# Conditioned block: two gated FFNs around a softmax-attention and mLSTM mixer

A Trainium2 kernel in Tile, and a series of changes to it. Each change is traced through the code, then its result is given.

The kernel runs a gated FFN, a mixer of eight softmax-attention heads and four mLSTM heads, and a second gated FFN over 256 tokens of width 2048. Weights stream in by DMA, most are split into a high and a low part, and each product of split weights is three matmuls into PSUM tiles of tag `mm` (five buffers); the mixer's small products use tag `aux` (three buffers). Mixer work is written as Python generators in the list `side`. After each weight chunk `step` calls `advance(NP)`, which steps generators from the front of the list until `NP` of them return something other than `True`. Names in `done`, tested by `wait` and `until`, fix the order in which the code writes tiles that share a tag's slots.

## The inputs

The reference program's inputs, by name, type and shape:

~~~text
x: float32 [1, 256, 2048]
c: float32 [1, 2048]
w_ada: float32 [1, 2048, 18432]
b_ada: float32 [1, 18432]
ffn1_w_in: float32 [1, 2048, 11264]
ffn1_w_out: float32 [1, 5632, 2048]
ln1_g: float32 [1, 2048]
ln1_b: float32 [1, 2048]
w_in: float32 [1, 2048, 6160]
fox_f_bias: float32 [1, 8]
mlstm_conv_w: float32 [1, 4, 1024]
mlstm_conv_b: float32 [1, 1024]
mlstm_i_bias: float32 [1, 4]
mlstm_f_bias: float32 [1, 4]
mlstm_norm_g: float32 [1, 1024]
w_out: float32 [1, 2048, 2048]
ln2_g: float32 [1, 2048]
ln2_b: float32 [1, 2048]
ffn2_w_in: float32 [1, 2048, 11264]
ffn2_w_out: float32 [1, 5632, 2048]
ln3_g: float32 [1, 2048]
ln3_b: float32 [1, 2048]
~~~

## The kernel

This version passes the check below. Parts that the changes do not touch are left out, as marked.

~~~python
from contextlib import ExitStack, contextmanager
import concourse.bass as bass
import concourse.tile as tile
from concourse import mybir
from concourse._compat import with_exitstack
F32 = mybir.dt.float32
F32R = mybir.dt.float32r
AF = mybir.ActivationFunctionType
ALU = mybir.AluOpType
AX = mybir.AxisListType
PSUM = bass.MemoryType.PSUM
P = 128
T = 256
D = 2048
KD = D // P
DFF = 5632
KF = DFF // P
ALPHA = 2.0 ** 0.25
EPS = 1e-5
NFH = 8
NMH = 4
MV = 256
C_FQ, C_FK, C_FV = 0, 1024, 2048
C_MQ, C_MK, C_MV, C_MO = 3080, 3592, 4104, 5136
QK_SCALE = 128.0 ** -0.5
NEG = -1.0e30
# ... lines 27 to 34 left out
):
    nc = tc.nc
    V, S, G_, PE, SP = nc.vector, nc.scalar, nc.gpsimd, nc.tensor, nc.sync
    cst = ctx.enter_context(tc.tile_pool(name="cst", bufs=1))
    wp = ctx.enter_context(tc.tile_pool(name="wp", bufs=1))
    def gap(pool, nbytes, name):
        pool.tile([P, nbytes // 4], F32, tag=name, name=name)
    wp.tile([P, 4, 520], F32, tag="raw", bufs=3, name="raw_place")
    gap(wp, 320, "gap_hi")
    wp.tile([P, 1024], F32R, tag="hi", bufs=6, name="hi_place")
    wp.tile([P, 10], F32, tag="sums", bufs=4, name="sums_place")
    wp.tile([P, 2, 3], F32, tag="nm", bufs=4, name="nm_place")
    wp.tile([P, 1024], F32R, tag="lo", bufs=6, name="lo_place")
    ap = ctx.enter_context(tc.tile_pool(name="ap", bufs=1))
    sm = ctx.enter_context(tc.tile_pool(name="sm", bufs=2))
    pm = ctx.enter_context(tc.tile_pool(name="pm", bufs=5, space=PSUM))
    pa = ctx.enter_context(tc.tile_pool(name="pa", bufs=3, space=PSUM))
    def mm_tile(name):
        return pm.tile([P, 512], F32, tag="mm", name=name)
    def aux_tile(name):
        return pa.tile([P, 512], F32, tag="aux", name=name)
    ident = cst.tile([P, P], F32, name="ident")
# ... lines 57 to 59 left out
    tri = ap.tile([P, 2 * P], F32, tag="ahi", name="tri")
# ... lines 61 to 63 left out
    trir = cst.tile([P, 2 * P], F32R, name="trir")
# ... lines 65 to 67 left out
    crow = ap.tile([KD, P], F32, tag="alo", name="crow")
    SP.dma_start(crow, c[0].rearrange("(k p) -> k p", p=P))
    res = cst.tile([P, 2, D], F32, name="res")
    for a in range(2):
        SP.dma_start(res[:, a, :], x[0, a * P:(a + 1) * P, :])
    csil = cst.tile([P, KD], F32, name="csil")
# ... lines 74 to 76 left out
    bcol = cst.tile([P, 9, KD], F32, name="bcol")
    mhalf = cst.tile([P, 8], F32, name="mhalf")
    G_.memset(mhalf, -0.5)
    def load_bcol():
        brow = ap.tile([72, 2, P], F32, tag="ahi", name="brow")
        SP.dma_start(brow, b_ada[0].rearrange("(h r p) -> r h p", h=2, p=P))
        bps = aux_tile("bps")
        for i in range(2):
            PE.transpose(bps[:, i * 72:(i + 1) * 72], brow[:, i, :], ident[:72, :72])
        V.tensor_copy(bcol.rearrange("p v k -> p (v k)"), bps[:, :144])
        for v in (1, 4, 7):
            V.tensor_scalar_add(bcol[:, v, :], bcol[:, v, :], 1.0)
    gbias = cst.tile([P, 16], F32, name="gbias")
    hcol = cst.tile([P, 8, 6], F32, name="hcol")
    def load_mixer_smalls():
        hrow = ap.tile([6, 1024], F32, tag="acc", name="hrow")
# ... lines 93 to 106 left out
    def pinned():
        with ExitStack() as s:
            for i in pin.values():
                s.enter_context(tc.issue_after(i))
            yield
    def split(src, hi, lo):
        S.copy(hi, src)
        return V.tensor_tensor(out=lo, in0=src, in1=hi.bitcast(F32), op=ALU.subtract)
    scsh = cst.tile([P, 9, KD], F32, name="scsh")
    gate = cst.tile([P, D], F32, name="gate")
    def pair_cols(v, j):
        return w_ada[0, :, v * D:(v + 2) * D].rearrange("k (v n) -> k v n", v=2)[:, :, j * 512:(j + 1) * 512]
    def ada_acc(acc, raw, k):
        if k == 0:
            V.tensor_scalar_mul(acc, raw, csil[:, k:k + 1])
        else:
            V.scalar_tensor_tensor(out=acc, in0=raw, scalar=csil[:, k:k + 1], in1=acc,
                                   op0=ALU.mult, op1=ALU.add)
    def ada_split(acc, tag):
        ahi = ap.tile([P, 512], F32R, tag="ahi", name=f"ahi{tag}")
        alo = ap.tile([P, 512], F32R, tag="alo", name=f"alo{tag}")
        split(acc, ahi, alo)
        return ahi, alo
    def ada_sum(parts, tag):
        bc = aux_tile(f"bc{tag}")
        for i in range(2):
            PE.matmul(bc, onesr, parts[i], start=i == 0, stop=i == 1)
        return bc
    def ada_pair(v, js):
        for j in js:
            src = pair_cols(v, j)
            acc = ap.tile([P, 2, 512], F32, tag="acc", name=f"acc{v}_{j}")
            for k in range(KD):
                raw = ap.tile([P, 2, 512], F32, tag="araw", bufs=2, name=f"ar{v}_{j}_{k}")
# ... lines 141 to 143 left out
            for i in range(2):
# ... lines 145 to 148 left out
                dg = ap.tile([P, 4, P], F32, tag="alo", name=f"dg{v}_{j}_{i}")
# ... lines 150 to 154 left out
    def ada_gate(v, s):
        for j in range(2):
            c0 = v * D + j * 1024
            acc = ap.tile([P, 1024], F32, tag="acc", name=f"acc{v}_{j}")
            for k in range(KD):
                raw = ap.tile([P, 1024], F32, tag="araw", bufs=2, name=f"ar{v}_{j}_{k}")
# ... lines 161 to 175 left out
    PAUSE = 1
    def ada_queue(*parts):
        def gen():
            for p in parts:
                yield from p
                parts_done[0] += 1
                yield PAUSE
        ada_left["g"] = gen()
    parts_done = [0]
    owed = [0]
    def pump(n):
        owed[0] += n
        while owed[0] >= 1:
            with pinned():
                got = next(ada_left["g"], 0)
            if got is PAUSE:
                break
            owed[0] -= 1
    def need(n):
        while parts_done[0] < n and next(ada_left["g"], 0) != 0:
            owed[0] = 0
    def rsqrt(dst, vv):
        n = vv.shape[-1]
        gap(sm, n * 4, f"rq{n}")
        G_.tensor_tensor(out=dst, in0=vv, in1=mhalf[:, :n], op=ALU.pow)
    def together(*gens):
        gens = list(gens)
        while gens:
            gens = [g for g in gens if next(g, 0) is None]
    def row_std(mv, rs, st):
        V.bn_aggr(mv, st)
        yield
        V.tensor_scalar_add(mv[:, 1:2], mv[:, 1:2], EPS)
        yield
        rsqrt(rs, mv[:, 1:2])
        yield
    def small(n, tag, name):
        return (wp if tag == "sums" else sm).tile([P, n], F32, tag=tag, bufs=4, name=name)
    def stat_tile(tag):
        return sm.tile([P, 4, 6], F32, tag="st", bufs=6, name=f"st_{tag}")
    seq = [0]
    def ntag():
        seq[0] += 1
        return str(seq[0])
    def modulate_both(v, j, rs, xT):
        xf = npool.tile([P, 4, T], F32, tag="xf", name=f"xf{ntag()}")
# ... lines 222 to 242 left out
    def modulate_tile(v, a, k0, nk, rs, xT, xs=None, on_v=False):
        ts_ = slice(a * P, (a + 1) * P)
        n = npool.tile([P, nk * P], F32, tag="n", bufs=2, name=f"n_{ntag()}")
# ... lines 246 to 255 left out
        xf = npool.tile([P, nk, P], F32, tag="xf" if xs is None else "xe", bufs=2 if xs is None else 6,
# ... lines 257 to 272 left out
    def new_xT(tag):
        return (xp.tile([P, KD, T], F32R, name=f"xhi_{tag}"), xp.tile([P, KD, T], F32R, name=f"xlo_{tag}"))
    def load_w(src, nk, w, name, by_parts=False, behind=None, into=None):
        raw = wp.tile([P, nk, w], F32, tag="raw", bufs=3, name=f"raw_{name}")
# ... lines 277 to 280 left out
        for q in range(nk // h):
# ... lines 282 to 293 left out
            hi = wp.tile([P, h, w], F32R, tag="hi", bufs=6, name=f"hi_{name}{q}")
            lo = wp.tile([P, h, w], F32R, tag="lo", bufs=6, name=f"lo_{name}{q}")
# ... lines 296 to 301 left out
    def mm3(o, ah, al, bh, bl, start, stop):
        PE.matmul(o, ah, bh, start=start, stop=False)
        PE.matmul(o, ah, bl, start=False, stop=False)
        PE.matmul(o, al, bh, start=False, stop=stop)
    def cols_form_a(src, c0, outs, xT, name, npump, halves=(0, 1)):
        xhi, xlo = xT
        for kh in halves:
            for k8, hi, lo in load_w(src[kh * 1024:(kh + 1) * 1024, c0:c0 + 256], 8, 256, f"{name}_{kh}"):
                k = kh * 8 + k8
                for f in range(2):
                    fs = slice(f * P, (f + 1) * P)
                    mm3(outs[f], hi[:, fs], lo[:, fs], xhi[:, k, :], xlo[:, k, :],
                        k == 8 * halves[0], k == 8 * halves[-1] + 7)
            npump()
    def ffn_in(w, xT, hT, j0, tag, npump):
        for j in range(j0, DFF // 256):
            ps = [mm_tile(f"gu_{tag}{j}_{f}") for f in range(2)]
            for gu in range(2):
                last = gu and j == DFF // 256 - 1
                cols_form_a(w, gu * DFF + j * 256, [p[:, gu * T:(gu + 1) * T] for p in ps], xT,
                            f"{tag}i{j}_{gu}", (lambda: None) if last else npump)
            for f in range(2):
                sg = sm.tile([P, T], F32, tag="sg", bufs=2, name=f"sg_{tag}{j}_{f}")
                S.activation(sg, ps[f][:, :T], AF.Silu)
                pin["h"] = V.tensor_tensor(out=hT[:, 2 * j + f, :], in0=sg, in1=ps[f][:, T:], op=ALU.mult).ins
        for _ in range(2):
            npump()
    def out_proj(w, rows, nk, tag, npump, finish, before=None, turned=False, spare=None):
        st = [stat_tile(f"{tag}{a}") for a in range(2)]
        nheld = 4 if spare else 3
        col = 0
        late = []
        def catch_up(n):
            while n and late:
                if next(late[0], 0) == 0:
                    late.pop(0)
                else:
                    n -= 1
        for width in (1024, 512, 512):
            nb, kn = width // 512, 2048 // width
            nu = nk // kn
            us = list(range(nu))
            if turned:
                us = us[nu // 2:] + us[nu // 4:nu // 2] + us[:nu // 4]
            ps = {(a, b): mm_tile(f"o_{tag}{col}{a}{b}") for b in range(nb) for a in range(2)}
            lastg = col + width == D
            held = []
            def products(a, args):
                ts_ = slice(a * P, (a + 1) * P)
                for k, hh, hl, hi, lo in args:
                    for b in range(nb):
                        mm3(ps[a, b], hh[:, ts_], hl[:, ts_], hi[:, b * 512:(b + 1) * 512],
                            lo[:, b * 512:(b + 1) * 512], k == us[0] * kn, k == us[-1] * kn + kn - 1)
# ... lines 355 to 389 left out
            if lastg:
                catch_up(99)
                finish(lambda a: products(a, held), add_up, st)
            else:
                col += width
    def ln_params(g, b, tag):
        lg = lnp.tile([P, D], F32, tag="lg", name=f"lg_{tag}")
        lb = lnp.tile([P, D], F32, tag="lb", name=f"lb_{tag}")
        SP.dma_start(lg, g.to_broadcast([P, D]))
        SP.dma_start(lb, b.to_broadcast([P, D]))
        return lg, lb
# ... lines 401 to 440 left out
    def boundary(add_up, st, lgb, v, tag, xT, entry, nk, raws):
# ... lines 442 to 446 left out
        def w_hi():
            k = len(ws)
            hi = wp.tile([P, 1024], F32R, tag="hi", bufs=6, name=f"hi_{tag}e{k}")
            S.copy(hi, raws[k // 2][:, k % 2, :])
            ws.append((k, hi, wp.tile([P, 1024], F32R, tag="lo", bufs=6, name=f"lo_{tag}e{k}")))
        def w_lo(k):
            V.tensor_tensor(out=ws[k][2], in0=raws[k // 2][:, k % 2, :], in1=ws[k][1].bitcast(F32), op=ALU.subtract)
# ... lines 454 to 526 left out
            def first(a, j):
                r = res[:, a, j * 1024:(j + 1) * 1024]
                V.scalar_tensor_tensor(out=r, in0=r, scalar=mv[a][:, 0:1], in1=lgb[0][:, j * 1024:(j + 1) * 1024],
                                       op0=ALU.subtract, op1=ALU.mult)
            def second(a, c0, c1):
                r = res[:, a, c0:c1]
                V.scalar_tensor_tensor(out=r, in0=r, scalar=rs[a], in1=lgb[1][:, c0:c1], op0=ALU.mult, op1=ALU.add)
                SP.dma_start(out[0, a * P:(a + 1) * P, c0:c1], r)
# ... lines 535 to 547 left out
        def split_products(a, k, hi, lo, start, stop):
            ts_ = slice(a * P, (a + 1) * P)
            for b in range(2):
                bs = slice(b * 512, (b + 1) * 512)
                mm3(ps[a, b], xT[0][:, k, ts_], xT[1][:, k, ts_], hi[:, bs], lo[:, bs], start, stop)
# ... lines 553 to 566 left out
    def entry_of(load, got, u0, u1):
        for u in range(u0, u1):
            got[u] = []
            for item in load(u):
                got[u].append(item)
                yield
    R_F, R_IN, R_OUT, R_MX, R_A, R_B = 1.25, 1.2, 1, 1.42, 1.05, .6
    NP = 2
    right = dict(side="right")
    def at(rate):
        return lambda: pump(rate)
    NE = 24
    class Rows:
        def __init__(self, early, late):
            self.parts = early, late
        def __getitem__(self, key):
            p, f, t = key
            a, b = (f.start, f.stop) if isinstance(f, slice) else (f, f + 1)
            assert b <= NE or a >= NE
            r = self.parts[a >= NE][p, a % NE if a < NE else a - NE:b if b <= NE else b - NE, t]
            return r if isinstance(f, slice) else r[:, 0, :]
    hp = tc.alloc_tile_pool(name="hp1", bufs=1)
    h_late = hp.tile([P, KF - NE, T], F32, name="hT1b")
    h0 = [hp.tile([P, 2, T], F32R, name=f"h0_{i}") for i in range(2)]
    hp_early = tc.alloc_tile_pool(name="hp1e", bufs=1)
    hT = Rows(hp_early.tile([P, NE, T], F32, name="hT1a"), h_late)
    ep = tc.alloc_tile_pool(name="ep1", bufs=1)
    xp = tc.alloc_tile_pool(name="xp1", bufs=1, **right)
    npool = tc.alloc_tile_pool(name="np1", bufs=1, **right)
    xT = new_xT("f1")
    W1 = ffn1_w_in[0]
    def first_columns(j, acc, mb, ws, shifts=None):
        cps = aux_tile(f"cp{j}"), mm_tile(f"cq{j}")
        def column(q):
            cp = cps[q % 2][:, q:q + 2]
            qs = slice(q * P, (q + 1) * P)
            for v in range(2):
                if shifts is None:
                    PE.matmul(cp[:, v:v + 1], acc[:, v, qs], ones[:, 0:1], start=True, stop=True)
                elif v:
                    PE.matmul(cp[:, 1:2], acc[:, qs], ones[:, 0:1], start=True, stop=True)
                else:
                    PE.matmul(cp[:, 0:1], shifts[:, qs], ones[0:1, 0:1], start=True, stop=True)
            k = 4 * j + q
            V.tensor_tensor(out=scsh[:, 0:2, k:k + 1], in0=cp.unsqueeze(2), in1=bcol[:, 0:2, k:k + 1], op=ALU.add)
# ... lines 612 to 623 left out
    def first_ada0(ws):
# ... lines 625 to 627 left out
        shifts = ap.tile([P, 2, 512], F32, tag="acc", name="shifts")[0:1, 0, :]
        spots = [hT[:, 4 * i:4 * i + 4, :].rearrange("p f t -> p (f t)") for i in range(KF // 4)] + [gate[:, 1024:]]
        spots = [r.rearrange("p (v n) -> p v n", v=2) for r in spots]
        for k in range(KD):
            if k in (12, 13):
                raw = ap.tile([P, 2, 512], F32, tag="araw", bufs=2, name=f"ar0_0_{k}")
            elif k == 14:
                next(ws)
                raw = ep.tile([P, 2, 512], F32, tag="aw", name=f"ar0_0_{k}")
# ... lines 637 to 654 left out
    def first_ada(j):
        src = pair_cols(0, j)
        if j % 2:
            acc = ap.tile([P, 2, 512], F32, tag="acc", name=f"acc0_{j}")
        else:
            acc = gate[:, :1024].rearrange("p (v n) -> p v n", v=2)
        for k in range(KD):
            where, tag, n = (ep, "aw", 1) if k % 3 == 2 else (ap, "araw", 2)
            raw = where.tile([P, 2, 512], F32, tag=tag, bufs=n, name=f"ar0_{j}_{k}")
# ... lines 664 to 677 left out
    NS = 12
    def first_part(f0, f1):
        if f0 < KF:
            return hT[:, f0:f1, :]
        return gate[:, 1024 + (f0 - KF) * T:1024 + (f1 - KF) * T].rearrange("p (f t) -> p f t", t=T)
    def first_w(j, i):
        c0 = (i % 2) * DFF + i // 2 * 512
        for k, hi, lo in load_w(W1[j * 512:(j + 1) * 512, c0:c0 + 512], 4, 512, f"s{j}_{i}",
                                not i + j):
            yield 4 * j + k, hi, lo
    def first_in(j, i, ws):
# ... lines 689 to 697 left out
        for b, ps in enumerate(pss):
# ... lines 699 to 704 left out
            if j == 3 and gu:
                for f in range(f0, f0 + 2):
                    sg = sm.tile([P, T], F32, tag="sg", bufs=2, name=f"sgs{f}")
# ... lines 708 to 710 left out
    def ws_halves():
        it = first_w(0, 0)
        for _ in range(2):
            ws.extend(next(it) for _ in range(2))
            yield
# ... lines 716 to 751 left out
    lnp = tc.alloc_tile_pool(name="ln1", bufs=1, **right)
    lgb = ln_params(ln1_g, ln1_b, "1")
    for t in ("hhi", "hlo"):
        lnp.tile([P, 2, T], F32R, tag=t, bufs=6, name=f"{t}_place")
    gap(lnp, 320, "gap_h")
    need(1)
    W = w_in[0]
    def mo_raw(u):
        raw = wp.tile([P, 2, 1024], F32, tag="raw", bufs=3, name=f"raw_mo{u}")
        SP.dma_start(raw, W[u * 256:(u + 1) * 256, C_MO:C_MO + 1024].rearrange("(k p) n -> p k n", p=P))
        return raw
    def mo_load(u):
        for k, hi, lo in load_w(W[u * 256:(u + 1) * 256, C_MO:C_MO + 1024], 2, 1024, f"mo_{u}", u == 3):
            yield 2 * u + k, hi, lo
    ent = {}
    def finish1(products, add_up, st):
        need(2)
        products(0)
        products(1)
        ent["dead"].release()
        hp.release()
        ent["xp"] = tc.alloc_tile_pool(name="xp2", bufs=1)
        gap(ent["xp"], 544, "gap_x")
        ent["np"] = tc.alloc_tile_pool(name="np2", bufs=1)
        ent["f"] = (add_up, st)
    def h_rows(k):
        if first:
            hhi, hlo = first.pop()
        else:
            hhi = lnp.tile([P, 2, T], F32R, tag="hhi", bufs=6, name=f"hh{ntag()}")
            hlo = lnp.tile([P, 2, T], F32R, tag="hlo", bufs=6, name=f"hl{ntag()}")
        split(hT[:, k:k + 2, :], hhi, hlo)
        return [(hhi[:, q, :], hlo[:, q, :]) for q in range(2)]
    first = [h0]
    def dead_rows():
        hp_early.release()
        ent["dead"] = dp = tc.alloc_tile_pool(name="dead", bufs=1)
        his, los = ([dp.tile([P, 2, 512], F32R, name=f"d{x}{q}") for q in range(2)] for x in ("hi", "lo"))
        for i in range(2):
            first.append([dp.tile([P, 2, T], F32R, name=f"d{x}{i}") for x in ("hh", "hl")])
        return [(his[q], [los[q]]) for q in range(2)]
    out_proj(ffn1_w_out[0], h_rows, KF, "f1", at(R_OUT), finish1, spare=dead_rows)
    xp, npool = ent["xp"], ent["np"]
    xT = new_xT("mx")
    raws = [mo_raw(u) for u in range(3)]
    mow = {}
    fence, _, xs, ws = boundary(*ent["f"], lgb, 3, "1", xT, entry_of(mo_load, mow, 3, 6), KD, raws)
    lnp.release()
    def sigmoid_table():
        q = sm.tile([P, 1], F32, tag="rq1", name="rq_table")
        tc.keep_in_program_order(S.activation(q, mhalf[:, :1], AF.Sigmoid))
# ... lines 803 to 807 left out
    mx = tc.alloc_tile_pool(name="mx", bufs=1, **right)
    yF = mx.tile([P, NFH, T], F32, tag="yF", name="yF")
    def m_tile(name, dt=F32):
        return mx.tile([P, 2, MV + 2], dt, tag="m", bufs=9, name=name)
    yM = [m_tile(f"yM{h}") for h in range(NMH)]
    og = [m_tile(f"og{h}") for h in range(NMH)]
    mask2 = mx.tile([P, 2 * P], F32, name="mask2")
    G_.memset(mask2, 0.0)
    G_.affine_select(out=mask2[:, P:], in_=mask2[:, P:], compare_op=ALU.is_ge, fill=NEG, base=0,
                     pattern=[[-1, P]], channel_multiplier=1)
    side = []
    done = set()
    def advance(n):
        for g in list(side):
            if n == 0:
                break
            got = next(g, 0)
            if got == 0:
                side.remove(g)
            n -= got is not True
    def until(names):
        while not done.issuperset(names):
            advance(NP)
    def step():
        pump(R_MX)
        advance(NP)
    def wait(names):
        while not done.issuperset(names):
            yield True
    emptied = [None]
    def cols_form_b(c0, col, ws, use, name):
        ps = {(a, b): mm_tile(f"b_{name}{col}{a}{b}") for b in range(len(ws)) for a in range(2)}
        cb = [sum(ws[:b]) for b in range(len(ws) + 1)]
        for u in range(4):
            for k4, hi, lo in load_w(W[u * 512:(u + 1) * 512, c0 + col:c0 + col + cb[-1]], 4, cb[-1],
                                     f"{name}{col}_{u}", behind=emptied[0] if u else None):
                k = u * 4 + k4
                for a in range(2):
                    ts_ = slice(a * P, (a + 1) * P)
                    for b in range(len(ws)):
                        bs = slice(cb[b], cb[b + 1])
                        mm3(ps[a, b][:, :ws[b]], xhi[:, k, ts_], xlo[:, k, ts_], hi[:, bs], lo[:, bs],
                            k == 0, k == KD - 1)
            step()
        for b in range(len(ws)):
            for a in range(2):
                emptied[0] = use(col + cb[b], a, ps[a, b], ws[b]).ins
    def log_sigmoid(dst, src):
        ab = sm.tile([P, 2, 12], F32, tag="ab", bufs=1, name="ab")
        V.scalar_tensor_tensor(out=ab, in0=src, scalar=-1.0, in1=src, op0=ALU.mult, op1=ALU.max)
        S.activation(ab, ab, AF.Exp, scale=-1.0)
        S.activation(ab, ab, AF.Ln, bias=1.0)
        V.tensor_scalar_min(dst, src, 0.0)
        V.tensor_tensor(out=dst, in0=dst, in1=ab, op=ALU.subtract)
    def cumsum_col(dst, lf, n, tag):
        ps = aux_tile(f"cc_{tag}")
        PE.matmul(ps[:, 0:n], triu1[:, :P], lf[:, 0, :], start=True, stop=True)
        PE.matmul(ps[:, n:2 * n], ones, lf[:, 0, :], start=True, stop=False)
        PE.matmul(ps[:, n:2 * n], triu1[:, :P], lf[:, 1, :], start=False, stop=True)
        V.tensor_copy(dst, ps[:, :2 * n].rearrange("p (a n) -> p a n", a=2))
    def form_a_four(c0, name, before_last=lambda: None):
        ps = [mm_tile(f"pr_{name}{i}") for i in range(2)]
        for u in range(4):
            if u == 3:
                before_last()
            for k4, hi, lo in load_w(W[u * 512:(u + 1) * 512, c0:c0 + 512], 4, 512, f"{name}{u}"):
                k = 4 * u + k4
                for f in range(4):
                    fs = slice(f * P, (f + 1) * P)
                    mm3(ps[f // 2][:, f % 2 * T:(f % 2 + 1) * T], hi[:, fs], lo[:, fs], xhi[:, k, :], xlo[:, k, :],
                        k + f % 2 == 0, k + f % 2 == KD)
            step()
        return [ps[f // 2][:, f % 2 * T:(f % 2 + 1) * T] for f in range(4)]
    gz = mx.tile([P, 2, 16], F32, name="gz")
    def use_fv(col, a, ps, w):
        wv = min(w, 1024 - col)
        out_ = S.copy(yF[:, col // P:(col + wv) // P, a * P:(a + 1) * P],
                      ps[:, :wv].rearrange("p (h n) -> p h n", n=P))
        if wv < w:
            out_ = S.copy(gz[:, a, 0:8], ps[:, wv:w])
            V.tensor_tensor(out=gz[:, a, 0:8], in0=gz[:, a, 0:8], in1=gbias[:, 0:8], op=ALU.add)
        return out_
    lg = mx.tile([P, 2, 12], F32, name="lg")
    ccol = mx.tile([P, 2, 12], F32, name="ccol")
    fcol, mcol = ccol[:, :, 0:8], ccol[:, :, 8:12]
    LO = 32
    nfrow = mx.tile([P, T], F32R, name="nfrow")
    ng = mx.tile([P, T], F32R, name="ng")
    lg2 = mx.tile([P, 2, LO + 8], F32, name="lg2")
    acol = mx.tile([P, 2, LO + 4], F32, name="acol")
    for t in (nfrow.bitcast(F32), ng.bitcast(F32), lg2, acol):
        G_.memset(t, 0.0)
    rowsel = mx.tile([P, 8], F32R, name="rowsel")
    V.tensor_tensor(out=rowsel, in0=ident[:, :8], in1=ident[:, LO:LO + 8], op=ALU.add)
    def sel(h):
        return rowsel[:, h:h + 1].to_broadcast([P, P])
    def earlier(h, n):
        n = (h - 4) % 8 - n
        return [(n + 4) % 8] if n >= 0 else []
    def fox_head(qs, h):
        yield from wait(["gates"] + [f"turned{e}" for e in earlier(h, 3)])
        lps = aux_tile(f"lps{h}")
        s = mx.tile([P, 3 * P], F32, tag="s", bufs=3, name=f"s{h}")
        nm = wp.tile([P, 2, 3], F32, tag="nm", bufs=4, name=f"nm{h}")
        for qt in range(2):
            cs = slice(qt * P, P + qt * T)
            nk = P * (qt + 1)
            PE.matmul(lps[:, cs], qs[:, 0, qt * P:(qt + 1) * P], qs[:, 1, :nk], start=True, stop=False)
            PE.matmul(lps[:, cs], sel(h), nfrow[:, :nk], start=False, stop=True)
        cols = [slice(0, P), slice(P, 3 * P)]
        with tc.manual_schedule(engines={mybir.EngineType.DVE}):
            for qt, cs in enumerate(cols):
                V.scalar_tensor_tensor(out=s[:, cs], in0=lps[:, cs], scalar=fcol[:, qt, h:h + 1],
                                       in1=mask2[:, T - P * (qt + 1):], op0=ALU.add, op1=ALU.add)
            for qt, cs in enumerate(cols):
                V.tensor_reduce(out=nm[:, qt, 0:1], in_=s[:, cs], axis=AX.X, op=ALU.max, negate=True)
        for qt, cs in enumerate(cols):
            S.activation(s[:, cs], s[:, cs], AF.Exp, bias=nm[:, qt, 0:1], accum_out=nm[:, qt, 1:2])
        for qt, cs in enumerate(cols):
            V.reciprocal(nm[:, qt, 2:3], nm[:, qt, 1:2])
            S.mul(s[:, cs], s[:, cs], nm[:, qt, 2:3])
        done.add(f"qs{h}")
        yield
        yield True
        yield from wait([f"row{e}" for e in earlier(h, 2)])
        tps = aux_tile(f"ptp{h}")
        for i in range(3):
            PE.transpose(tps[:, i * P:(i + 1) * P], s[:, i * P:(i + 1) * P], ident)
        if h in (2, 3):
            pT = mx.tile([P, 2, T + 4], F32, tag="u", bufs=2, name=f"pT{h}").rearrange("p a t -> p (a t)")
        else:
            pT = mx.tile([P, 3 * P], F32, tag="pT", bufs=2, name=f"pT{h}")
        S.copy(pT[:, :3 * P], tps[:, :3 * P])
        done.add(f"turned{h}")
        yield
        if h < 4:
            yield from wait(["fv0"])
        yps = aux_tile(f"yps{h}")
        PE.matmul(yps[:, :T], yF[:, h, :P], pT[:, :T], start=True, stop=False)
        PE.matmul(yps[:, P:T], yF[:, h, P:], pT[:, T:3 * P], start=False, stop=True)
        S.copy(yF[:, h, :], yps[:, :T])
        done.add(f"row{h}")
        yield
    for h in range(NMH):
        V.memset(yM[h][:, :, MV:], 1.0)
    def use_mv(col, a, ps, w):
        wv = min(w, 1024 - col)
        for i in range(0, wv, MV):
            out_ = S.copy(yM[(col + i) // MV][:, a, :MV], ps[:, i:i + MV])
        if wv < w:
            S.copy(gz[:, a, 12:16], ps[:, wv:wv + 4])
            out_ = S.copy(gz[:, a, 8:12], ps[:, wv + 4:w])
            V.tensor_tensor(out=gz[:, a, 8:12], in0=gz[:, a, 8:12], in1=gbias[:, 12:16], op=ALU.add)
            V.tensor_tensor(out=gz[:, a, 12:16], in0=gz[:, a, 12:16], in1=gbias[:, 8:12], op=ALU.add)
        return out_
    nacol = mx.tile([P, 2, 4], F32, name="nacol")
    em = mx.tile([P, 2, 4], F32, name="em")
    gp = [mx.tile([LO + 4, P + T], F32, name=f"gp{i}") for i in range(2)]
    def gates():
        log_sigmoid(lg, gz[:, :, 0:12])
        yield
        cumsum_col(ccol, lg, 12, "g")
        for i in (0, LO):
            V.tensor_copy(lg2[:, :, i:i + 8], lg[:, :, 0:8])
        ps = aux_tile("frow")
        PE.matmul(ps[:LO + 8, :T], lg2[:, 0, :], triu1, start=True, stop=False)
        PE.matmul(ps[:LO + 8, P:T], lg2[:, 1, :], triu1[:, :P], start=False, stop=True)
        S.mul(nfrow[:LO + 8], ps[:LO + 8, :T], -1.0)
        low = nfrow[LO:LO + 8]
        V.scalar_tensor_tensor(out=low, in0=ps[LO:LO + 8, :T], scalar=-1.0, in1=low.bitcast(F32),
                               op0=ALU.mult, op1=ALU.subtract)
        for i in (0, LO):
            V.tensor_tensor(out=acol[:, :, i:i + 4], in0=gz[:, :, 12:16], in1=mcol, op=ALU.subtract)
# ... lines 981 to 988 left out
        for i in range(8):
            sh = 1 << i
            V.tensor_tensor(out=gp[(i + 1) % 2][:, P:], in0=gp[i % 2][:, P:],
                            in1=gp[i % 2][:, P - sh:P + T - sh], op=ALU.max)
        S.copy(ng[:LO + 4], gp[0][:, P:])
        low = ng[LO:LO + 4]
        V.tensor_tensor(out=low, in0=gp[0][LO:, P:], in1=low.bitcast(F32), op=ALU.subtract)
        for _ in range(4):
            yield
        gps = aux_tile("gps")
        for a in range(2):
            PE.transpose(gps[:, a * 4:(a + 1) * 4], gp[0][:4, P + a * P:P + (a + 1) * P], ident[:4, :4])
        V.tensor_tensor(out=em, in0=mcol, in1=gps[:, :8].rearrange("p (a n) -> p a n", a=2), op=ALU.add)
        S.activation(em, em, AF.Exp, scale=-1.0)
        done.add("gates")
        yield
    def conv_part(us, os_, i):
        for h, o in enumerate(os_):
            hc = hcol[:, 4 * i + h, :]
            u, y = us[h // 2][:, h % 2, :], o[:, i, :]
            S.activation(y, u[:, 4:4 + T], AF.Identity, bias=hc[:, 4:5], scale=hc[:, 3:4])
            for jj in range(3):
                V.scalar_tensor_tensor(out=y, in0=u[:, 1 + jj:1 + jj + T], scalar=hc[:, jj:jj + 1], in1=y,
                                       op0=ALU.mult, op1=ALU.add)
            if h % 2:
                yield
        for o in os_:
            S.activation(o[:, i, :], o[:, i, :], AF.Silu)
            if i:
                S.mul(o[:, 1, :], o[:, 1, :], QK_SCALE)
        if i:
            q = sm.tile([P, 1], F32, tag="rq1", name="rq_exp")
            S.activation(q, os_[3][:, 1, 0:1], AF.Exp, scale=0.0)
        done.add(f"conv{i}")
        yield
    ss = mx.tile([P, 2, NMH], F32, name="ss")
    def hm(h):
        return yM[h][:, :, :MV]
    def mlstm_head(o, h):
        yield from wait(["gates", "conv1"] + [f"head{h - 2}"] * (h > 1) + [f"o{h - 1}"] * (h % 2))
        if h % 2:
            yield True
        qm, km = o[:, 0, :], o[:, 1, :]
        gb = aux_tile(f"gb{h}")
        sps = [aux_tile(f"sps{h}")[:, :T], gb[:, T:T + P]]
        dm = mx.tile([P, T + P], F32, tag="dm", bufs=2, name=f"dm{h}")
        PE.matmul(gb[:, :T], sel(h), ng, start=True, stop=True)
        for i in range(2):
            PE.matmul(sps[i], km[:, i * P:(i + 1) * P], qm[:, i * P:], start=True, stop=True)
        for i in range(2):
            d = dm[:, i * T:T + i * P]
            S.activation(d, gb[:, i * P:T], AF.Relu, bias=nacol[:, i, h:h + 1])
            S.activation(d, d, AF.Exp, scale=-1.0)
            V.tensor_tensor(out=d[:, :P], in0=d[:, :P], in1=triu1[:, :P], op=ALU.mult)
            V.tensor_tensor(out=d, in0=sps[i], in1=d, op=ALU.mult)
        done.add(f"o{h}")
        yield
        yield True
        nps = [aux_tile(f"nps{h}{tt}") for tt in range(2)]
        for tt in range(2):
            PE.matmul(nps[tt][:, :MV + 1], dm[:, tt * P:(tt + 1) * P], yM[h][:, 0, :MV + 1],
                      start=True, stop=tt == 0)
        PE.matmul(nps[1][:, :MV + 1], dm[:, T:], yM[h][:, 1, :MV + 1], start=False, stop=True)
        for tt in range(2):
            dn = sm.tile([P, 2], F32, tag="dn", bufs=4, name=f"dn{h}{tt}")
            V.scalar_tensor_tensor(out=dn[:, 0:1], in0=nps[tt][:, MV:MV + 1], scalar=-1.0, in1=em[:, tt, h:h + 1],
                                   op0=ALU.mult, op1=ALU.max)
            V.tensor_tensor(out=dn[:, 0:1], in0=nps[tt][:, MV:MV + 1], in1=dn[:, 0:1], op=ALU.max)
            V.reciprocal(dn[:, 1:2], dn[:, 0:1])
            S.mul(hm(h)[:, tt, :], nps[tt][:, :MV], dn[:, 1:2])
            S.activation(nps[tt][:, :MV], hm(h)[:, tt, :], AF.Square, accum_out=ss[:, tt, h:h + 1])
        done.add(f"head{h}")
        yield
    rr = mx.tile([P, 8], F32, name="rr")
    def mlstm_rms():
        yield from wait([f"head{h}" for h in range(NMH)])
        V.tensor_scalar(out=ss, in0=ss, scalar1=1.0 / MV, scalar2=EPS, op0=ALU.mult, op1=ALU.add)
        rsqrt(rr, ss.rearrange("p a n -> p (a n)"))
        done.add("rms")
        yield
    m_parts = {}
    def mlstm_out(h):
        yield from wait(["rms"])
        for tt in range(2):
            o = og[h][:, tt, :MV]
            V.scalar_tensor_tensor(out=o, in0=hm(h)[:, tt, :], scalar=rr[:, tt * 4 + h:tt * 4 + h + 1],
                                   in1=o, op0=ALU.mult, op1=ALU.mult)
        yield
        yp = aux_tile(f"ytp{h}")
        for tt in range(2):
            for b in range(2):
                PE.transpose(yp[:, b * T + tt * P:b * T + (tt + 1) * P],
                             og[h][:, tt, b * P:(b + 1) * P], ident)
        his, los = (m_tile(f"y{i}_{h}", F32R) for i in "hl")
        for b in range(2):
            hi, lo = m_parts[h, b] = his[:, b, :MV], los[:, b, :MV]
            y, g = yp[:, b * T:(b + 1) * T], hcol[:, 2 * h + b, 5:6]
            S.activation(hi, y, AF.Copy, scale=g)
            V.scalar_tensor_tensor(out=lo, in0=y, scalar=g, in1=hi.bitcast(F32), op0=ALU.mult, op1=ALU.subtract)
            done.add(f"row{8 + 2 * h + b}")
        yield
    for a in range(2):
        for h in range(NMH):
            emptied[0] = S.activation(og[h][:, a, :MV], mps[a, h // 2][:, h % 2 * MV:(h % 2 + 1) * MV],
                                      AF.Sigmoid).ins
    cols_form_b(C_FV, 512, [256, 264], use_fv, "fv")
    cols_form_b(C_MV, 512, [256, 264], use_mv, "mv")
    side.append(gates())
    cols_form_b(C_MV, 0, [512], use_mv, "mv")
    def new_qk(name, before):
        until(before)
        return mx.tile([P, 2, T], F32, tag="qk", bufs=4, name=name)
    def fox_heads(h0, name, before):
        qs = {}
        def queries():
            for h in range(h0, h0 + 4):
                qs[h] = new_qk(f"qs{h}", before(h))
                S.mul(qs[h][:, 0, :], psq[h - h0], QK_SCALE)
        psq = form_a_four(C_FQ + h0 * P, f"f{name}")
        psk = form_a_four(C_FK + h0 * P, f"f{name}k", queries)
        for h in range(h0, h0 + 4):
            S.copy(qs[h][:, 1, :], psk[h - h0])
            side.append(fox_head(qs[h], h))
    for i, c0 in enumerate((C_MQ, C_MK)):
        ps = form_a_four(c0, f"m{i}")
        if i:
            until(["conv0"])
        us = [mx.tile([P, 2, T + 4], F32, tag="u", bufs=2, name=f"u_{i}_{h}") for h in range(2)]
        for u in us:
            V.memset(u[:, :, 0:4], 0.0)
        for h in range(NMH):
            S.copy(us[h // 2][:, h % 2, 4:], ps[h])
        if i == 0:
            os_ = [new_qk(f"o_{h}", ()) for h in range(NMH)]
        side.append(conv_part(us, os_, i))
    side += [mlstm_head(o, h) for h, o in enumerate(os_)]
    side.append(mlstm_rms())
    NP = 3
    fox_heads(4, "b", lambda h: [f"o{h - 4}"])
    side += [mlstm_out(h) for h in range(NMH)]
    fox_heads(0, "a", lambda h: [f"qs{h + 4}"])
    cols_form_b(C_FV, 0, [512], use_fv, "fv")
    done.add("fv0")
    xp.release()
    lnp = tc.alloc_tile_pool(name="ln2", bufs=1)
    lgb = ln_params(ln2_g, ln2_b, "2")
    def before(k):
        until([f"row{i}" for i in (k, k + 1)])
        if k == 2:
            need(4)
    gap(lnp, 224, "gap_y")
    yhi, ylo = (lnp.tile([P, NFH, T], F32R, name=f"y{i}") for i in ("hi", "lo"))
    def y_rows(k):
        if k >= 8:
            return [m_parts[(k - 8) // 2, b] for b in range(2)]
        hi, lo = yhi[:, k:k + 2, :], ylo[:, k:k + 2, :]
        if f"parts{k}" not in done:
            split(yF[:, k:k + 2, :], hi, lo)
            done.add(f"parts{k}")
        return [(hi[:, q, :], lo[:, q, :]) for q in range(2)]
    W2 = ffn2_w_in[0]
    def gu_raw(u):
        raw = wp.tile([P, 2, 2, 512], F32, tag="raw", bufs=3, name=f"raw_gu{u}")
        src = W2[u * 256:(u + 1) * 256, :].rearrange("k (g n) -> k g n", g=2)[:, :, :512]
        for k in range(2):
            SP.dma_start(raw[:, k], src[k * P:(k + 1) * P])
        return raw.rearrange("p k g n -> p k (g n)")
    def gu_load(u):
        raw = gu_raw(u)
        for k in range(2):
            hi = wp.tile([P, 1024], F32R, tag="hi", bufs=6, name=f"hi_gu{u}{k}")
            lo = wp.tile([P, 1024], F32R, tag="lo", bufs=6, name=f"lo_gu{u}{k}")
            for b in range(2):
                bs = slice(b * 512, (b + 1) * 512)
                split(raw[:, k, bs], hi[:, bs], lo[:, bs])
            yield 2 * u + k, hi, lo
    def finish2(products, add_up, st):
        products(0)
        products(1)
        mx.release()
        ent["xp"] = tc.alloc_tile_pool(name="xp3", bufs=1, **right)
        ent["np"] = tc.alloc_tile_pool(name="np3", bufs=1, **right)
        ent["f"] = (add_up, st)
    def dead_heads():
        hi = mx.tile([P, 2, 2, 512], F32R, tag="yF", name="yw")
        lo = [mx.tile([P, 1, 512], F32R, tag="qk", bufs=4, name=f"yw{k}") for k in range(4)]
        return [(hi[:, q], lo[2 * q:2 * q + 2]) for q in range(2)]
    out_proj(w_out[0], y_rows, KD, "mx", step, finish2, before, True, dead_heads)
    xp, npool = ent["xp"], ent["np"]
    xT = new_xT("f2")
# ... lines 1179 to 1186 left out
    hp = tc.alloc_tile_pool(name="hp2", bufs=1)
    hT = hp.tile([P, KF, T], F32, name="hT2")
    first.append([hp.tile([P, 2, T], F32R, name=f"h1_{i}") for i in range(2)])
    npool = tc.alloc_tile_pool(name="np4", bufs=1, **right)
    def part(a, g):
        i = 36 + 4 * a + 2 * g
        return hT[:, i:i + 2, :].rearrange("p f t -> p (f t)")
# ... lines 1194 to 1196 left out
    def half_in(j, kh, tag):
        ps = [mm_tile(f"{tag}{j}_{f}") for f in range(2)]
        for gu in range(2):
            cols_form_a(W2, gu * DFF + j * 256, [p[:, gu * T:(gu + 1) * T] for p in ps], xT,
                        f"{tag}{j}_{gu}", at(R_B if kh else R_A), (kh,))
        return ps
    def late_features(i, n):
        need(n)
        mb = modulate_both(6, i, mr2, xT)
        next(mb)
        return mb
# ... lines 1208 to 1219 left out
    gups = {(a, g): mm_tile(f"gf{g}{a}") for a in range(2) for g in range(2)}
    cols_1024([], {}, [], {}, gu_load, gups, xT, at(R_B), 4, 8, lambda: [None for _ in mb])
    for a in range(2):
        for g in range(2):
# ... lines 1224 to 1226 left out
    for j in range(2, 10):
# ... lines 1228 to 1234 left out
        for f in range(2):
# ... lines 1236 to 1239 left out
            sg = sm.tile([P, T], F32, tag="sg", bufs=2, name=f"sgf{i}")
# ... lines 1241 to 1246 left out
    lnp = tc.alloc_tile_pool(name="ln3", bufs=1, **right)
    lgb = ln_params(ln3_g, ln3_b, "3")
    for t in ("hhi", "hlo"):
        lnp.tile([P, 2, T], F32R, tag=t, bufs=6, name=f"{t}_place")
    gap(lnp, 320, "gap_h")
    def finish3(products, add_up, st):
        to_out(products, add_up, st, lgb)
# ... lines 1254 to 1256 left out
_INS = ['x', 'c', 'w_ada', 'b_ada', 'ffn1_w_in', 'ffn1_w_out', 'ln1_g', 'ln1_b', 'w_in', 'fox_f_bias',
        'mlstm_conv_w', 'mlstm_conv_b', 'mlstm_i_bias', 'mlstm_f_bias', 'mlstm_norm_g', 'w_out',
        'ln2_g', 'ln2_b', 'ffn2_w_in', 'ffn2_w_out', 'ln3_g', 'ln3_b']
_OUTS = [((1, 256, 2048), 'float32')]
def kernel(**inputs):
    import numpy as _np
    import concourse.bacc as _bacc
    import concourse.tile as _tile
    from concourse import mybir as _mybir
    from concourse.bass_utils import run_bass_kernel_spmd as _run
    nc = _bacc.Bacc("TRN2", target_bir_lowering=False, num_devices=1)
    arrays, args = {}, []
    for name in _INS:
        a = _np.ascontiguousarray(inputs[name])
        arrays[f"in_{name}_dram"] = a
        args.append(nc.dram_tensor(f"in_{name}_dram", a.shape, _mybir.dt.from_np(a.dtype), kind="ExternalInput").ap())
    for i, (shape, dtype) in enumerate(_OUTS):
        dt = _mybir.dt.from_np(_np.dtype(dtype))
        args.append(nc.dram_tensor(f"out_{i}_dram", shape, dt, kind="ExternalOutput").ap())
# ... lines 1276 to 1280 left out
~~~

## The check

Each version is built for the chip and then run in the instruction-level simulator with its race detector on. The run must end, and the outputs must be finite and agree with the reference within bounds. A version can fail by a data race (a PSUM bank conflict among them), a semaphore race, a deadlock, NaN or inf, wrong values, a read of memory that it has not written, or a refusal by the build. The simulator fills memory that was never written with NaN and refuses most reads of bytes that still belong to an earlier tile. Tile gives a tile its slot at its first write; tiles of one tag take their slots in the order in which the code first writes them, while other ready work may be reordered; a deadlock over slots is found when the kernel is built.

## Change 1, to the kernel above

~~~diff
--- before.py
+++ after.py
@@ -901,13 +901,10 @@
     V.tensor_tensor(out=rowsel, in0=ident[:, :8], in1=ident[:, LO:LO + 8], op=ALU.add)
     def sel(h):
         return rowsel[:, h:h + 1].to_broadcast([P, P])
-    def earlier(h, n):
-        n = (h - 4) % 8 - n
-        return [(n + 4) % 8] if n >= 0 else []
     def fox_head(qs, h):
-        yield from wait(["gates"] + [f"turned{e}" for e in earlier(h, 3)])
+        yield from wait(["gates"])
         lps = aux_tile(f"lps{h}")
-        s = mx.tile([P, 3 * P], F32, tag="s", bufs=3, name=f"s{h}")
+        s = mx.tile([P, 3 * P], F32, tag="s", bufs=2, name=f"s{h}")
         nm = wp.tile([P, 2, 3], F32, tag="nm", bufs=4, name=f"nm{h}")
         for qt in range(2):
             cs = slice(qt * P, P + qt * T)
@@ -928,8 +925,6 @@
             S.mul(s[:, cs], s[:, cs], nm[:, qt, 2:3])
         done.add(f"qs{h}")
         yield
-        yield True
-        yield from wait([f"row{e}" for e in earlier(h, 2)])
         tps = aux_tile(f"ptp{h}")
         for i in range(3):
             PE.transpose(tps[:, i * P:(i + 1) * P], s[:, i * P:(i + 1) * P], ident)
@@ -938,7 +933,6 @@
         else:
             pT = mx.tile([P, 3 * P], F32, tag="pT", bufs=2, name=f"pT{h}")
         S.copy(pT[:, :3 * P], tps[:, :3 * P])
-        done.add(f"turned{h}")
         yield
         if h < 4:
             yield from wait(["fv0"])
@@ -1025,9 +1019,7 @@
     def hm(h):
         return yM[h][:, :, :MV]
     def mlstm_head(o, h):
-        yield from wait(["gates", "conv1"] + [f"head{h - 2}"] * (h > 1) + [f"o{h - 1}"] * (h % 2))
-        if h % 2:
-            yield True
+        yield from wait(["gates", "conv1"])
         qm, km = o[:, 0, :], o[:, 1, :]
         gb = aux_tile(f"gb{h}")
         sps = [aux_tile(f"sps{h}")[:, :T], gb[:, T:T + P]]
@@ -1109,6 +1101,7 @@
         for h in range(h0, h0 + 4):
             S.copy(qs[h][:, 1, :], psk[h - h0])
             side.append(fox_head(qs[h], h))
+    fox_heads(4, "b", lambda h: ())
     for i, c0 in enumerate((C_MQ, C_MK)):
         ps = form_a_four(c0, f"m{i}")
         if i:
@@ -1119,14 +1112,12 @@
         for h in range(NMH):
             S.copy(us[h // 2][:, h % 2, 4:], ps[h])
         if i == 0:
-            os_ = [new_qk(f"o_{h}", ()) for h in range(NMH)]
+            os_ = [new_qk(f"o_{h}", [f"qs{h + 4}"]) for h in range(NMH)]
         side.append(conv_part(us, os_, i))
     side += [mlstm_head(o, h) for h, o in enumerate(os_)]
     side.append(mlstm_rms())
-    NP = 3
-    fox_heads(4, "b", lambda h: [f"o{h - 4}"])
     side += [mlstm_out(h) for h in range(NMH)]
-    fox_heads(0, "a", lambda h: [f"qs{h + 4}"])
+    fox_heads(0, "a", lambda h: [f"o{h}"])
     cols_form_b(C_FV, 0, [512], use_fv, "fv")
     done.add("fv0")
     xp.release()
~~~

The change runs `fox_heads(4, ...)` before the mLSTM query/key loop, drops the staging waits in `fox_head` and `mlstm_head`, keeps `NP` at 2 and cuts tag `s` to two buffers. Two things are to be checked: whether the order in which `advance` steps the `mlstm_head` generators lets two `dm` and three `aux` slots come free, and whether each `until` covers the last reads of the `qk` slot reused.

`advance` stops after two nexts that do not return `True`. The second `conv_part` stands before the heads and needs three nexts and an end. The call with its third next also runs head 0 up to `done.add(f"o{h}")`. The next call ends `conv_part`, gets `True` from head 0 and starts head 1. The call after that runs head 0's `nps` part and only then starts head 2; head 1's `nps` part likewise precedes head 3.

So each `dm` slot has had its last reader written before it is asked for again. `gb` and `sps`, like the two `nps`, are read in the part that writes them, so no `aux` slot of a head is held over a yield. `fox_head` keeps `s` over one yield; older heads are stepped first and a call starts at most two, so two buffers serve. The same order bounds `pT`, which heads 4 to 7 hold over one yield; heads 0 and 1 then hold one each until `fv0`, and heads 2 and 3 use tag `u`.

`qs{h}` enters `done` after the `lps` matmuls, the last reads of `qs`. `o{h}` enters after the `sps` matmuls read `km` and `qm`, and `conv1` precedes them. Each `until` runs before the new tile is written, so the four `qk` slots come free in turn.

Verdict: it passes the check.

Result: the version passed the check.

## Change 2, on top of change 1

~~~diff
--- before.py
+++ after.py
@@ -1116,8 +1116,10 @@
         side.append(conv_part(us, os_, i))
     side += [mlstm_head(o, h) for h, o in enumerate(os_)]
     side.append(mlstm_rms())
+    NP = 3
+    fox_heads(4, "b", lambda h: [f"o{h - 4}"])
     side += [mlstm_out(h) for h in range(NMH)]
-    fox_heads(0, "a", lambda h: [f"o{h}"])
+    fox_heads(0, "a", lambda h: [f"qs{h + 4}"])
     cols_form_b(C_FV, 0, [512], use_fv, "fv")
     done.add("fv0")
     xp.release()
~~~

The change adds a `fox_heads(4, ...)` call after the mLSTM heads, keeping the earlier one, sets `NP` to 3 there, and makes `fox_heads(0, ...)` wait on `qs{h+4}`. Two things are to be checked: whether `yF[:, h, :]` holds the values from `use_fv` whenever a `fox_head` multiplies by it, and whether `qs{h+4}` in `done` marks the last reads of the `qk` slots that `fox_heads(0, ...)` takes.

`use_fv` fills `yF` for heads 4 to 7 once. The first four `fox_head`s end with `S.copy(yF[:, h, :], yps[:, :T])`, and the added call queues four more that multiply by that output: wrong values, which only a run would show. The first set also put `qs4` to `qs7` into `done`, so these names no longer mark the second set's reads.

A fault of the build is met earlier, at `dm`. `NP` is now 3. In the third call of the first `form_a_four` in the added `fox_heads`, `conv_part` adds `conv1` and heads 0 and 1 each fill a `dm`. In the fourth, `conv_part` ends, heads 0 and 1 return `True` from their `yield True`, and heads 2 and 3 start.

Head 2's `dm` needs one of two slots, freed only by the `nps` matmuls of heads 0 and 1. Those `aux` tiles come after `gb` and `sps` of heads 2 and 3. Head 2's `gb` and `sps` and head 3's `gb` fill three `aux` slots and drain only into the new `dm`s. Head 3's `sps` waits for them, `nps` stands behind it, and `dm` waits for `nps`: a deadlock.

Verdict: it deadlocks.

Result: the version deadlocked.

~~~text
DeadlockException: Deadlock detected!
Tile dm2_11080 (needed by I-11084, InstActivation from kernel.py::1032) is waiting for a slot of tag 'dm' of pool 'mx' (bufs=2); all of that tag's slots are held by dm0_10986, dm1_11000.
Tile sps3_11093 (needed by I-11096, InstMatmult from kernel.py::1029) is waiting for a slot of tag 'aux' of pool 'pa' (bufs=3); all of that tag's slots are held by gb2_11078, gb3_11092, sps2_11079.
Tile qs7_11388 (needed by I-11389, InstActivation from kernel.py::1098) is waiting for a slot of tag 'qk' of pool 'mx' (bufs=4); all of that tag's slots are held by o_3_10473, qs4_11382, qs5_11384, qs6_11386.
[cut]
~~~

## Change 3, to the kernel above

~~~diff
--- before.py
+++ after.py
@@ -928,7 +928,6 @@
             S.mul(s[:, cs], s[:, cs], nm[:, qt, 2:3])
         done.add(f"qs{h}")
         yield
-        yield True
         yield from wait([f"row{e}" for e in earlier(h, 2)])
         tps = aux_tile(f"ptp{h}")
         for i in range(3):
@@ -1025,9 +1024,7 @@
     def hm(h):
         return yM[h][:, :, :MV]
     def mlstm_head(o, h):
-        yield from wait(["gates", "conv1"] + [f"head{h - 2}"] * (h > 1) + [f"o{h - 1}"] * (h % 2))
-        if h % 2:
-            yield True
+        yield from wait(["gates", "conv1"])
         qm, km = o[:, 0, :], o[:, 1, :]
         gb = aux_tile(f"gb{h}")
         sps = [aux_tile(f"sps{h}")[:, :T], gb[:, T:T + P]]
@@ -1123,9 +1120,9 @@
         side.append(conv_part(us, os_, i))
     side += [mlstm_head(o, h) for h, o in enumerate(os_)]
     side.append(mlstm_rms())
+    side += [mlstm_out(h) for h in range(NMH)]
     NP = 3
     fox_heads(4, "b", lambda h: [f"o{h - 4}"])
-    side += [mlstm_out(h) for h in range(NMH)]
     fox_heads(0, "a", lambda h: [f"qs{h + 4}"])
     cols_form_b(C_FV, 0, [512], use_fv, "fv")
     done.add("fv0")
~~~

The change drops the `yield True` before the transposes in `fox_head` and the staging in `mlstm_head`, and queues `mlstm_out` before `fox_heads(4, ...)`. Two things are to be checked: whether the unstaged `mlstm_head` generators are stepped so that two `dm` and three `aux` slots always come free, and whether the remaining `turned` and `row` waits in `fox_head` suffice for the `s`, `pT` and `aux` slots.

Twelve calls have come since `gates` was queued; by its yields, one of them in the lines left out, it ended in the eighth, and `conv_part` 0 ended during the second `form_a_four`. So `side` starts with `conv_part` 1, then the heads; `mlstm_rms` and `mlstm_out` return `True`. With `NP = 3`, the third call in `fox_heads(4, ...)` steps `conv_part` to `conv1` and runs heads 0 and 1 up to their first bare `yield`: both `dm` slots are held. The fourth call ends `conv_part`, gets `True` from heads 0 and 1, and starts heads 2 and 3.

Now `gb` and `sps` of heads 2 and 3, four `aux` tiles, precede the first `nps`. Three get slots. Head 2's pair and head 3's `gb` are read only into the new `dm`s. Head 2's `dm` waits for an `nps` matmul to read head 0's or 1's; `nps` stands behind head 3's `sps`, which waits for an `aux` slot. The circle is closed.

In `fox_head`, `turned` of three heads back covers the three `s` buffers, and `row` of two back covers two `pT`. Its `aux` tiles are read before the next yield. That place holds but cannot open the circle.

Verdict: it deadlocks.

Result: the version deadlocked.

~~~text
DeadlockException: Deadlock detected!
Tile sps3_10459 (needed by I-10462, InstMatmult from kernel.py::1034) is waiting for a slot of tag 'aux' of pool 'pa' (bufs=3); all of that tag's slots are held by gb2_10444, gb3_10458, sps2_10445.
Tile dm2_10446 (needed by I-10450, InstActivation from kernel.py::1037) is waiting for a slot of tag 'dm' of pool 'mx' (bufs=2); all of that tag's slots are held by dm0_10332, dm1_10346.
Tile qs7_10737 (needed by I-10738, InstActivation from kernel.py::1103) is waiting for a slot of tag 'qk' of pool 'mx' (bufs=4); all of that tag's slots are held by o_3_9835, qs4_10731, qs5_10733, qs6_10735.
Tile ahi5_0_1_11094 (needed by I-11096, InstTensorCopy from kernel.py::113) is waiting for a slot of tag 'ahi' of pool 'ap' (bufs=1); all of that tag's slots are held by ahi5_0_0_10945.
[cut]
~~~

## Change 4, on top of change 1

~~~diff
--- before.py
+++ after.py
@@ -904,7 +904,7 @@
     def fox_head(qs, h):
         yield from wait(["gates"])
         lps = aux_tile(f"lps{h}")
-        s = mx.tile([P, 3 * P], F32, tag="s", bufs=2, name=f"s{h}")
+        s = mx.tile([P, 3 * P], F32, tag="s", bufs=3, name=f"s{h}")
         nm = wp.tile([P, 2, 3], F32, tag="nm", bufs=4, name=f"nm{h}")
         for qt in range(2):
             cs = slice(qt * P, P + qt * T)
@@ -933,6 +933,7 @@
         else:
             pT = mx.tile([P, 3 * P], F32, tag="pT", bufs=2, name=f"pT{h}")
         S.copy(pT[:, :3 * P], tps[:, :3 * P])
+        done.add(f"turned{h}")
         yield
         if h < 4:
             yield from wait(["fv0"])
@@ -1101,7 +1102,6 @@
         for h in range(h0, h0 + 4):
             S.copy(qs[h][:, 1, :], psk[h - h0])
             side.append(fox_head(qs[h], h))
-    fox_heads(4, "b", lambda h: ())
     for i, c0 in enumerate((C_MQ, C_MK)):
         ps = form_a_four(c0, f"m{i}")
         if i:
@@ -1112,12 +1112,14 @@
         for h in range(NMH):
             S.copy(us[h // 2][:, h % 2, 4:], ps[h])
         if i == 0:
-            os_ = [new_qk(f"o_{h}", [f"qs{h + 4}"]) for h in range(NMH)]
+            os_ = [new_qk(f"o_{h}", ()) for h in range(NMH)]
         side.append(conv_part(us, os_, i))
     side += [mlstm_head(o, h) for h, o in enumerate(os_)]
     side.append(mlstm_rms())
     side += [mlstm_out(h) for h in range(NMH)]
-    fox_heads(0, "a", lambda h: [f"o{h}"])
+    NP = 3
+    fox_heads(4, "b", lambda h: [f"o{h - 4}"])
+    fox_heads(0, "a", lambda h: [f"qs{h + 4}"])
     cols_form_b(C_FV, 0, [512], use_fv, "fv")
     done.add("fv0")
     xp.release()
~~~

The change moves `fox_heads(4, ...)` behind the queued `mlstm_out` generators with `NP = 3`, gives tag `s` three buffers, adapts the `qk` waits and records `turned{h}` in `done`. Two things are to be checked: whether `mlstm_head`, waiting only on `gates` and `conv1`, is stepped in an order that two `dm` and three `aux` slots can serve, and whether `fox_head` needs no wait on `turned{h}`.

`mlstm_head` yields `None` after `done.add(f"o{h}")`, then `True`, and only then writes its `nps` matmuls, the readers of `dm`. When `fox_heads(4, ...)` begins with `NP = 3`, `conv_part` 1 is ahead of the heads and needs three nexts. The third call of `form_a_four` therefore finishes `conv1` and starts heads 0 and 1, which take both `dm` slots. In the fourth, the end of `conv_part` counts one, the `True` of heads 0 and 1 counts nothing, and heads 2 and 3 start.

Head 2 must write a third `dm`, so it waits for `nps` of head 0 or 1. In tag `aux` those come after `gb`, `sps` of head 2 and `gb`, `sps` of head 3. The first three occupy all three slots and can be drained only into `dm`s of heads 2 and 3. The fourth waits for a slot, `nps` waits behind the fourth, and `dm` waits for `nps`: the build finds a deadlock.

`turned{h}` is read by nobody. A call takes older `fox_head`s to their transposes first and starts at most three, so three `s` buffers need no such wait.

Verdict: it deadlocks.

Result: the version deadlocked.

~~~text
DeadlockException: Deadlock detected!
Tile sps3_10459 (needed by I-10462, InstMatmult from kernel.py::1030) is waiting for a slot of tag 'aux' of pool 'pa' (bufs=3); all of that tag's slots are held by gb2_10444, gb3_10458, sps2_10445.
Tile dm2_10446 (needed by I-10450, InstActivation from kernel.py::1033) is waiting for a slot of tag 'dm' of pool 'mx' (bufs=2); all of that tag's slots are held by dm0_10332, dm1_10346.
Tile qs7_10737 (needed by I-10738, InstActivation from kernel.py::1099) is waiting for a slot of tag 'qk' of pool 'mx' (bufs=4); all of that tag's slots are held by o_3_9835, qs4_10731, qs5_10733, qs6_10735.
Tile ahi5_0_1_11094 (needed by I-11096, InstTensorCopy from kernel.py::113) is waiting for a slot of tag 'ahi' of pool 'ap' (bufs=1); all of that tag's slots are held by ahi5_0_0_10945.
[cut]
~~~
